# A change to a kernel

A Trainium2 kernel in Tile. Each change is traced through the code before it is run; then its result is given, and at the end why.

## The inputs

From the reference program:

~~~python
D_MODEL = 1024
BATCH = 1
SEQ = 256
DEPTH = 2
HEAD_DIM = 64
N_MIXERS = 2
DSW_GROUPS = ((128, 1), (512, 4), (2048, 16))
DSW_N_GROUPS = len(DSW_GROUPS)
DSW_HEADS_PER_GROUP = D_MODEL // (2 * HEAD_DIM)
DSW_HEADS = DSW_N_GROUPS * DSW_HEADS_PER_GROUP
DSW_OUT_WIDTH = DSW_HEADS_PER_GROUP * HEAD_DIM
MOBA_HEADS = D_MODEL // HEAD_DIM
MOBA_BLOCK = 256
MOBA_TOPK = 3
MOBA_Q_CHUNK = 32
D_FF = 4 * D_MODEL
REL_BUCKETS = 32
REL_MAX_DISTANCE = 2048
BIAS_HEADS = max(DSW_HEADS, MOBA_HEADS)
N_A_LAYERS = (DEPTH + 1) // 2
N_B_LAYERS = DEPTH // 2
EPS = 1e-6
NEG = -1e30
SCALE = HEAD_DIM ** -0.5
CTX_LEN = 256
GRID_W = 64
ROPE_THETA = 10000.0
QBLK = 128
A_HEADS = (D_MODEL // 2) // HEAD_DIM
A_KV_HEADS = A_HEADS // 4
A_WIDTH = A_HEADS * HEAD_DIM
B_WIDTH = D_MODEL - A_WIDTH
CONV_WIDTH = 31
AB_IN = A_WIDTH + 2 * A_KV_HEADS * HEAD_DIM + 2 * B_WIDTH
C_HEADS = (D_MODEL // 2) // HEAD_DIM
C_KV_HEADS = C_HEADS // 4
C_WIDTH = C_HEADS * HEAD_DIM
WINDOW = 128
def setup_inputs(seed=0):
    out = dict(first_inputs(seed))
    for name, value in second_inputs(seed + 1).items():
        if name != "x":
            out[name + "_2"] = value
    return out
def setup_inputs(seed=0):
    import zlib
    import numpy as np
    out = dict(_drawn_inputs(seed))
    spreads = {}
    factors = {'norm_mix': 4.647,
     'norm_ffn': 3.232,
     'a_q_gain': 8.0,
     'a_k_gain': 8.0,
     'b_q_gain': 8.0,
     'b_k_gain': 8.0,
     'ctx_2': 3.723,
     'mod_b_2': 2.802,
     'ln1_g_2': 8.0,
     'ln2_g_2': 5.759,
     'q_norm_a_2': 8.0,
     'k_norm_a_2': 8.0,
     'conv_b_2': 8.0,
     'conv_ln_g_2': 8.0,
     'conv_ln_b_2': 8.0,
     'q_norm_c_2': 8.0,
     'k_norm_c_2': 22.826,
     'sink_c_2': 8.0,
     'pool_scale_2': 8.0,
     'rt_grp_b_2': 8.0,
     'rt_exp_b_2': 8.0}
    for name, (base, spread) in spreads.items():
        noise = np.random.default_rng([zlib.crc32(name.encode()), seed]).standard_normal(out[name].shape)
        drawn = base * np.exp(spread * noise) if base else spread * noise
        out[name] = jnp.asarray(drawn.astype(out[name].dtype))
    for name, factor in factors.items():
        out[name] = (out[name] * factor).astype(out[name].dtype)
    return out
~~~

## The kernel

This version passes the check below. Parts that the changes do not touch are left out, as marked.

~~~python
import heapq
import math
from contextlib import ExitStack
import numpy as np
import concourse.bass as bass
import concourse.tile as tile
from concourse import mybir
F32 = mybir.dt.float32
F32R = mybir.dt.float32r
I32 = mybir.dt.int32
AF = mybir.ActivationFunctionType
OP = mybir.AluOpType
# ... lines 13 to 18 left out
HD = 64
NE = 32
RING = 5
SPLITS = 4
# ... lines 23 to 102 left out
def body(tc, d, dump=None):
    nc = tc.nc
    es = ExitStack()
    with es:
        const = es.enter_context(tc.tile_pool(name="const", bufs=1))
        small = es.enter_context(tc.tile_pool(name="small", bufs=4))
# ... lines 109 to 111 left out
        ring = es.enter_context(tc.tile_pool(name="ring", bufs=RING))
# ... lines 113 to 125 left out
        epsc = const.tile([128, 1], F32, name="epsc")
        nc.vector.memset(epsc, EPS)
# ... lines 128 to 130 left out
        def defer(n, fn):
            seq[0] += 1
            heapq.heappush(due, (clock[0] + n, seq[0], fn))
# ... lines 134 to 146 left out
        def turn_later(key, n, fn):
            there.add(key)
            turns[key] = fn
            defer(n, lambda: turn_now(key))
# ... lines 151 to 162 left out
        def pump():
            while len(units) < len(plan):
                src, extra = plan[len(units)]
                pool = next((p for p in free if free[p] > 0 and (extra or p is ring)), None)
# ... lines 167 to 172 left out
                else:
                    n, nk = src.shape[1], src.shape[0] // 128
                    v = t[:, :nk * n].rearrange("p (k n) -> p k n", k=nk)
                    nc.sync.dma_start(v, src.rearrange("(k p) n -> p k n", p=128))
                units.append(v)
                owner.append(pool)
        def consumed(j):
# ... lines 180 to 187 stand in the diff
                self.hold = False
                self.held = 0
                for _ in range(n):
                    self.emit()
            def resume(self, n=SPLITS):
                for _ in range(min(n, self.held)):
                    self.held -= 1
                    self.emit()
            def emit(self):
                if self.hold:
                    self.held += 1
                    return
                if not self.queue:
                    if self.next in self.skip:
                        self.next += 1
                    if self.next == self.last:
                        return
                    u = units[self.next]
                    nk, n = u.shape[1], u.shape[2]
                    step = min(nk, 1024 // n)
                    self.queue = [(u[:, k:k + step], self.next if k + step == nk else None) for k in range(0, nk, step)]
                    self.next += 1
                w, end = self.queue.pop(0)
                nk, n = w.shape[1], w.shape[2]
                t = self.pool.tile([128, 2048], F32, name="w").bitcast(F32R)
# ... lines 213 to 219 stand in the diff
        def gemm(sp, xs, tiles, specs, psum_of, done, start=True, stop=True, late=False, free=True):
            j0 = sp.pos
            for i, t in enumerate(tiles):
                j = j0
                for c, n, ksubs in specs:
                    ps = psum_of(c, t)
                    nk = sum(len(ks) for ks in ksubs)
                    m = 0
                    for ks in ksubs:
                        for k, (wh, wl) in zip(ks, sp.subs[j]):
                            xh, xl = xs(k, t)
                            first, last = start and m == 0, stop and m == nk - 1
                            nc.tensor.matmul(ps[:, :n], xh, wh, start=first, stop=False)
                            nc.tensor.matmul(ps[:, :n], xh, wl, start=False, stop=False)
                            nc.tensor.matmul(ps[:, :n], xl, wh, start=False, stop=last)
                            m += 1
                        j += 1
                        last_use = free and i == len(tiles) - 1
                        if late:
                            tick()
                        if last_use and not (late and ks is ksubs[-1]):
                            sp.emit()
# ... lines 242 to 244 left out
                    if last_use and late:
                        sp.emit()
            sp.pos = j
        def gemm_all(sp, xs, tiles, n, ksubs, done):
            ps = [acc() for _ in tiles]
            view = lambda i: ps[i][:, :n]
            m, nk = 0, sum(len(ks) for ks in ksubs)
            for ks in ksubs:
                sub = sp.subs[sp.pos]
                sp.pos += 1
                for i, t in enumerate(tiles):
                    for k, (wh, wl) in zip(ks, sub):
                        xh, xl = xs(k, t)
                        nc.tensor.matmul(view(i), xh, wh, start=k == 0, stop=False)
                        nc.tensor.matmul(view(i), xh, wl, start=False, stop=False)
                        nc.tensor.matmul(view(i), xl, wh, start=False, stop=k == nk - 1)
                    tick()
                sp.emit()
            done([view(i) for i in range(len(tiles))])
# ... lines 264 to 269 left out
        def rstd_begin(ss, shape, n):
            sd = small.tile(shape, F32, name="sd")
            nc.scalar.activation(sd, ss, AF.Sqrt, bias=epsc, scale=1.0 / n)
            v = small.tile(shape, F32, name="nv")
            nc.vector.tensor_scalar(v, ss, 1.0 / n, EPS, op0=OP.mult, op1=OP.add)
            def end():
                r = small.tile(shape, F32, name="rstd")
                nc.vector.reciprocal(r, sd)
                nc.vector.tensor_tensor(sd, r, r, op=OP.mult)
                nc.vector.scalar_tensor_tensor(sd, sd, -0.5, v, op0=OP.mult, op1=OP.mult)
                nc.vector.scalar_tensor_tensor(r, sd, 1.5, r, op0=OP.add, op1=OP.mult)
                return r
            return end
        def rstd_of(ss, shape, n):
            return rstd_begin(ss, shape, n)()
        def split_T(ps, hi, lo):
            nc.scalar.activation(hi, ps, AF.Copy)
            nc.vector.tensor_tensor(lo, ps, hi.bitcast(F32), op=OP.subtract)
        class Normed:
            def __init__(self, l, parts=None, wk=None):
                self.l, self.parts, self.wk = l, parts, wk
                self.whole = None
                self.todo = {}
            def steps(self, src, t4, xn=None):
                if xn is None:
                    xn = self.wk.tile([128, D], F32, name="xn", bufs=2)
                ss = small.tile([128, 1], F32, name="ss")
                end = []
                def scale():
                    r = end[0]()
                    nc.scalar.activation(xn[:, 0:512], src[:, 0:512], AF.Copy, scale=r)
                    nc.vector.tensor_scalar(xn[:, 512:], src[:, 512:], r, None, op0=OP.mult)
                    self.todo[t4] = lambda: self.finish(xn, t4)
                return (lambda: nc.scalar.activation(xn, src, AF.Square, accum_out=ss),
                        lambda: end.append(rstd_begin(ss, [128, 1], D)), scale)
            def start(self, src, t4, xn=None, later=None):
                for f in self.steps(src, t4, xn):
                    f()
                if later is not None:
                    defer(later, lambda: self.need(t4))
            def need(self, t4):
                f = self.todo.pop(t4, None)
                if f:
                    f()
            def finish(self, xn, t4):
                s, t = TILES[t4]
                ts = slice(t * 128, (t + 1) * 128)
                for k2 in range(2):
# ... lines 318 to 322 left out
                    for kk in range(4):
# ... lines 324 to 327 left out
                        else:
                            nc.scalar.activation(f[:, kk], p[:, kk], AF.Identity, bias=sh, scale=sc)
                    if s in self.parts:
                        hi, lo = [h[:, 4 * k2:4 * k2 + 4, ts] for h in self.parts[s]]
                        nc.scalar.activation(hi, f, AF.Copy)
                        nc.gpsimd.tensor_tensor(lo, f, hi.bitcast(F32), op=OP.subtract)
            def __call__(self, k, t4):
                self.need(t4)
                s, t = TILES[t4]
                return [h[:, k, t * 128:(t + 1) * 128] for h in self.parts[s]]
        class Gained:
            def __init__(self, pool, gain):
                self.pool, self.gain = pool, gain
                self.hi = pool.tile([128, 8, 256], F32R, name="hi")
                self.lo = pool.tile([128, 8, 256], F32R, name="lo")
                self.ss, self.r, self.todo = {}, {}, {}
            def start(self, t, h, later):
# ... lines 345 to 348 left out
                defer(later, lambda: self.need(t, h))
            def need(self, t, h):
                f = self.todo.pop((t, h), None)
                if f:
                    f()
            def finish(self, src, t, h):
# ... lines 355 to 361 left out
                nc.vector.tensor_tensor(lo, p, hi.bitcast(F32), op=OP.subtract)
                nc.scalar.activation(self.pool.tile([128, 512], F32, name="sq"), src, AF.Square,
                                     accum_out=self.ss[t][:, h:h + 1])
                if h == 1:
                    s = small.tile([128, 1], F32, name="ss")
                    nc.vector.tensor_tensor(s, self.ss[t][:, 0:1], self.ss[t][:, 1:2], op=OP.add)
                    self.r[t] = rstd_of(s, [128, 1], D)
            def __call__(self, k, t):
                self.need(t, k // 4)
# ... lines 371 to 375 left out
        def heads(ap):
            return ap.rearrange("p (h d) -> p h d", d=HD)
        def head_rstd_begin(sq, ps, nh, pre=1.0):
            nc.scalar.activation(sq[:, :nh * HD], ps, AF.Square, scale=pre)
            ss = small.tile([128, 8], F32, name="hss")
            nc.vector.reduce_sum(ss[:, :nh], heads(sq[:, :nh * HD]), axis=AX.X)
            return rstd_begin(ss[:, :nh], [128, nh], HD)
# ... lines 383 to 389 left out
        class Mod:
            def __init__(self, pool, fring):
                self.pool, self.fring = pool, fring
                self.mb = []
                for j in range(2):
                    t = pool.tile([128, 512], F32, name=f"mb{j}")
                    nc.gpsimd.memset(t, 0.0)
                    self.mb.append(t)
                self.list = [(l, n) for l in range(2) for n in range(12)]
                self.i = 0
                self.todo = None
                self.load()
# ... lines 402 to 412 left out
            def step(self):
# ... lines 414 to 427 left out
                defer(4, self.flush)
# ... lines 429 to 451 left out
        def gate_load(wk, l, which, s, c=None):
# ... lines 453 to 472 left out
        class Bias:
            def __init__(self, wk, r0, n):
                self.args = wk, r0, n
                self.b = None
# ... lines 477 to 485 left out
        class Attention:
            def __init__(self, us):
                self.us = us
                self.a = self.i = self.v = 0
# ... lines 490 to 499 left out
            def step(self):
                if self.a < self.i + 3 and self.feed() and self.a < self.i + 3 and self.v == self.i:
                    return True
                last = self.v < self.i
# ... lines 504 to 507 left out
                elif not last:
                    return False
                if last:
# ... lines 511 to 519 left out
        def turn_P(wk, P, n, width=768):
# ... lines 521 to 531 left out
        class Output:
            def __init__(self, wk, parts, k0, t, later=2):
                self.O, self.den = None, small.tile([128, 8], F32, name="den", bufs=4)
                self.wk, self.parts, self.k0, self.t, self.left, self.later = wk, parts, k0, t, 8, later
                self.extra = self.todo = None
# ... lines 537 to 540 left out
            def ready(self):
# ... lines 542 to 546 left out
                rd = small.tile([128, 8], F32, name="rd")
                nc.vector.reciprocal(rd, self.den)
                o = self.wk.tile([128, 512], F32, name="o", bufs=2)
                nc.vector.tensor_tensor(heads(o), heads(self.O), b_(rd[:, :, None], [128, 8, HD]), op=OP.mult)
                self.todo = lambda: self.finish(o)
                defer(self.later, self.need)
            def need(self):
                f, self.todo = self.todo, None
                if f:
                    f()
# ... lines 557 to 565 left out
        class BiasUnit:
            def __init__(self, wk, t, rows_, QT, KT, V, bias, outs):
                self.__dict__.update(wk=wk, t=t, rows=rows_, QT=QT, KT=KT, V=V, bias=bias, outs=outs)
                self.nk = 128 * (t + 1)
            def ok(self):
                return True
            def logits(self):
# ... lines 573 to 577 left out
                self.mx = small.tile([128, 4], F32, name="mx")
                per = 512 // nk
                one = len(self.rows) == 1
                for i0 in range(0, len(flat), per):
# ... lines 582 to 588 left out
                    for i in ([0] if one else range(m)):
                        w = m if one else 1
                        nc.vector.tensor_tensor_reduce(
                            out=self.S3[:, i0 + i:i0 + i + w], in0=p[:, i:i + w], in1=b[:, i0 + i:i0 + i + w, 256 - nk:],
                            scale=1.0, scalar=-3e38 if (not one or i0 == 0) else self.mx[:, 0:1],
# ... lines 594 to 597 left out
                self.nm = small.tile([128, 4], F32, name="nm")
# ... lines 599 to 607 left out
            def values(self):
                nt = self.t + 1
                i = 0
                for r, gs in enumerate(self.rows):
                    o, c = self.outs[r]
                    out = o.psum()[:, c * HD:(c + 1) * HD]
                    last = len(gs) * nt - 1
                    for m, (h, j) in enumerate((h, j) for h in gs for j in range(nt)):
                        nc.tensor.matmul(out, self.PT[:, i * 128:(i + 1) * 128], self.V[:, j, h * HD:(h + 1) * HD],
                                         start=m == 0, stop=m == last)
# ... lines 618 to 620 left out
        def qk_chunk(wk, ps, dst, gain, t, pre):
# ... lines 622 to 624 left out
            nc.vector.tensor_tensor(heads(qn), heads(ps), b_(r[:, :, None], [128, 8, HD]), op=OP.mult)
            def turn():
# ... lines 627 to 629 left out
                nc.scalar.activation(dst[:, :, t * 128:(t + 1) * 128], p.rearrange("p (i t) -> p i t", t=128),
                                     AF.Copy, scale=gain)
            defer(5, turn)
        def attention_layer(name, sp, norm, G, Hg, bias0, gq, gk, mod, after):
            H = G * Hg
            cq = H // 8
            with ExitStack() as ph:
                wk = ph.enter_context(tc.tile_pool(name="wk" + name, bufs=1))
                QT = wk.tile([128, H // 2, 256], F32, name="QT")
                KT = wk.tile([128, H // 2, 256], F32, name="KT")
                V = wk.tile([128, 2, H * HD], F32, name="V")
# ... lines 641 to 646 left out
                def done(i, t, ps):
# ... lines 648 to 650 left out
                    else:
                        nc.scalar.activation(V[:, t, c * 512:(c + 1) * 512], ps, AF.Copy, scale=norm.r[t])
                with tc.tile_pool(name="qk" + name, bufs=1) as qk:
# ... lines 654 to 661 left out
                at = ph.enter_context(tc.tile_pool(name="at" + name, bufs=1))
# ... lines 663 to 673 left out
                def ahead(i):
                    if i % gap == gap - 1:
                        mod.step()
                        sp.resume(1)
                    if i % 4 == 0 and 0 < i // 4 < len(biases) - 1:
                        biases[i // 4 + 1].fetch()
                def last(i, t, ps):
                    done(i, t, ps)
                    if t == 0:
                        att.prime()
                sp.hold = True
                gemm(sp, norm, (0, 1), [(len(order) - 1, 512, K8)], new_acc, last)
                sp.hold = False
                att.run(ahead)
                sp.resume()
                def part(k, t):
                    outs[t, k // 4 * 8].need()
# ... lines 691 to 697 left out
        def ffn(name, sp, norm, mod, after, between=None):
            with ExitStack() as ph:
# ... lines 700 to 702 left out
                def w1(c):
# ... lines 704 to 706 left out
                    def done(_, t, ps):
                        r = wk.tile([128, 512], F32, name="r", bufs=2)
                        nc.scalar.activation(r, ps, AF.Relu, scale=norm.r[t])
# ... lines 710 to 747 left out
        def rope_tables(wk, gain, q, tb=None):
            gr = rows[:, gain:gain + HD]
            if q:
                g = wk.tile([128, HD], F32, name=f"gain{gain}")
                nc.vector.tensor_scalar(g, gr, HD ** -0.5, None, op0=OP.mult)
                gr = g
            if tb is None:
                tb = wk.tile([128, 2, 2, HD], F32, name=f"rtab{gain}")
# ... lines 756 to 760 left out
        def rotate(wk, q3, nh, tab, dst, s, t):
            tb, gr = tab
            if s:
                nc.vector.tensor_tensor(dst, q3, b_(gr[:, None, :], [128, nh, HD]), op=OP.mult)
                return
            b3 = heads(wk.tile([128, 512], F32, name="qb", bufs=2)[:, :nh * HD])
            nc.vector.tensor_tensor(b3[:, :, 0:32], q3[:, :, 32:64], b_(tb[:, t, None, 1, 0:32], [128, nh, 32]), op=OP.mult)
            nc.vector.tensor_tensor(b3[:, :, 32:64], q3[:, :, 0:32], b_(tb[:, t, None, 1, 32:64], [128, nh, 32]), op=OP.mult)
            nc.vector.tensor_tensor(dst, q3, b_(tb[:, t, None, 0], [128, nh, HD]), op=OP.mult)
            nc.vector.tensor_tensor(dst, dst, b3, op=OP.add)
        def gqa_q(wk, ps, tab, QT, t4, later):
            s, t = TILES[t4]
            qn = wk.tile([128, 512], F32, name="qn", bufs=2)
            qr = wk.tile([128, 4, 2, HD], F32, name="qr", bufs=2)
            end = head_rstd_begin(qr.rearrange("p i j d -> p (i j d)"), ps, 8)
            nc.scalar.activation(qn, ps, AF.Copy)
            def norm():
                nc.vector.tensor_tensor(heads(qn), heads(qn), b_(end()[:, :, None], [128, 8, HD]), op=OP.mult)
                rotate(wk, heads(qn), 8, tab, qr.rearrange("p i j d -> p j i d"), s, t)
                def turn():
                    p = trp()
                    for i in range(4):
                        nc.tensor.transpose(p[:, i * 128:(i + 1) * 128], qr[:, i].rearrange("p j d -> p (j d)"), ident)
                    nc.scalar.activation(QT[:, :, t * 128:(t + 1) * 128], p.rearrange("p (i t) -> p i t", t=128), AF.Copy)
                turn_later(("q", t4), later, turn)
            defer(1, norm)
# ... lines 787 to 793 stand in the diff
                nc.scalar.activation(qn[:, i * 128:(i + 1) * 128], ps[i][:, 0:128], AF.Copy)
                nc.scalar.activation(V[:, j0 + i], ps[i][:, 128:256], AF.Copy)
            ss = small.tile([128, 8], F32, name="hss")[:, :2 * n]
            nc.vector.reduce_sum(ss, heads(sq[:, :n * 128]), axis=AX.X)
            end = rstd_begin(ss, [128, 2 * n], HD)
            def norm():
                r = end()
                for i, t4 in enumerate(tiles):
                    q3 = heads(qn[:, i * 128:(i + 1) * 128])
                    nc.vector.tensor_tensor(q3, q3, b_(r[:, 2 * i:2 * i + 2, None], [128, 2, HD]), op=OP.mult)
                    rotate(wk, q3, 2, tab, kr[:, i], *TILES[t4])
                def turn():
                    p = trp()
                    for i in range(n):
                        nc.tensor.transpose(p[:, i * 128:(i + 1) * 128], kr[:, i].rearrange("p h d -> p (h d)"), ident)
                    nc.scalar.activation(KT[:, j0 * 128:(j0 + n) * 128], p[:, :n * 128], AF.Copy)
                turn_later(("k", tiles[0]), later, turn)
            defer(1, norm)
        class GqaUnit:
            def __init__(self, wk, t4, hs, QT, KT, V, nkt, out, band=None, sink=None, low=None, keys=()):
                self.__dict__.update(wk=wk, t4=t4, hs=hs, QT=QT, KT=KT, V=V, nkt=nkt, out=out, band=band, sink=sink, low=low)
                self.needs = [("q", t4), *keys]
                self.t = TILES[t4][1]
            def ok(self):
                return all(k in there and k not in turns for k in self.needs)
            def logits(self):
# ... lines 820 to 826 left out
                mx = small.tile([128, 4], F32, name="mx")
                self.src = p
                if self.band is not None:
                    h = self.hs[0]
                    nc.vector.tensor_tensor_reduce(out=self.P, in0=p, in1=self.band, scale=1.0, scalar=self.sink[:, h:h + 1],
# ... lines 832 to 834 left out
                else:
                    nc.vector.reduce_max(mx[:, :n], p[:, :n * nk].rearrange("p (g k) -> p g k", k=nk), axis=AX.X)
                    self.nm = small.tile([128, 4], F32, name="nm")[:, :n]
# ... lines 838 to 845 left out
            def values(self):
                for i, h in enumerate(self.hs):
                    for j in range(self.nkt):
                        m = i * self.nkt + j
                        nc.tensor.matmul(self.out.psum()[:, h * HD:(h + 1) * HD], self.PT[:, m * 128:(m + 1) * 128],
                                         self.V[:, j, (h // 4) * HD:(h // 4 + 1) * HD], start=j == 0, stop=j == self.nkt - 1)
                    self.out.ready()
        class Spare:
            def __init__(self, **share):
                self.queue = {e: [] for e in share}
                self.share = share
                self.credit = {e: 0.0 for e in share}
# ... lines 858 to 868 left out
        def gated_out(sp, wk, parts, tiles, c, gates, after, ks=K8):
            def done(_, t4, ps):
# ... lines 871 to 873 left out
                dst = streams[s][:, t, c * 512:(c + 1) * 512]
                (nc.vector if c else nc.gpsimd).tensor_tensor(dst, dst, g, op=OP.add)
                after(t4)
            gemm(sp, parts, tiles, [(c, 512, ks)], new_acc, done, late=c == 1)
# ... lines 878 to 883 left out
        class MixerAB:
            CHUNKS = {"gate": (1280, 512), "a": (768, 512), "kv": (512, 256), "q": (0, 512)}
            def __init__(self, es):
                self.es = es
                wk = self.wk = es.enter_context(tc.tile_pool(name="ab", bufs=1, side="right"))
                self.tq, self.tk = rope_tables(wk, R_QA, True), rope_tables(wk, R_KA, False)
                self.QT = {1: wk.tile([128, 4, 256], F32, name="QTc")}
                self.KT = wk.tile([128, 512], F32, name="KT")
                self.V = wk.tile([128, 4, 128], F32, name="V")
                self.y, self.GT, self.turned, self.halves = {}, {}, [0, 0], [0, 0]
                self.normable, self.normed = [], set()
                self.gone = set()
                self.parts_ = {}
                self.att = None
                self.spare = Spare(vector=0, gpsimd=0)
                on_tick.append(self.beside)
            def beside(self, dt):
# ... lines 901 to 903 left out
                for s in [s for s in self.normable if s in self.gone]:
                    self.normable.remove(s)
                    for t in range(2):
                        defer(1 + 2 * t, lambda s=s, t=t: self.lnorm_in(s, t))
# ... lines 908 to 912 left out
            def project(self, sp, norm, what, tiles, qk=None):
                n = self.CHUNKS[what][1]
                if what == "kv":
                    gemm_all(sp, norm, tiles, n, K8W,
                             lambda ps: gqa_kv(qk, ps, tiles, self.tk, self.KT, self.V, 0 if tiles[0] == 2 else 2, 5))
                else:
                    gemm(sp, norm, tiles, [(0, n, K8)], new_acc, lambda c, t4, ps: getattr(self, what)(t4, ps, qk))
            def plane(self, s, t):
                return self.y[s][:, 2 * t:2 * t + 2].rearrange("p k t -> p (k t)")
            def gate(self, t4, ps, _):
# ... lines 923 to 926 left out
            def a(self, t4, ps, _):
# ... lines 928 to 943 left out
                defer(3, turn)
# ... lines 945 to 949 left out
            def tap(self, s, k, e, j):
                w = cols[:, C_CW + 31 * k + j:C_CW + 31 * k + j + 1]
                v, g = self.y[s][:, k], self.GT[s][:, k, j:j + 256]
                if j == 0:
                    nc.scalar.activation(v, g, AF.Identity, scale=w, bias=col(C_CB + k))
                elif e == "vector":
                    nc.vector.scalar_tensor_tensor(v, g, w, v, op0=OP.mult, op1=OP.add)
                else:
                    m = self.wk.tile([128, 256], F32, name="tap", bufs=4)
                    nc.scalar.activation(m, g, AF.Copy, scale=w)
# ... lines 960 to 969 left out
            def half(self, s):
                self.halves[s] += 1
                if self.halves[s] == 2:
                    self.normable.append(s)
            def lnorm_in(self, s, t):
# ... lines 975 to 978 left out
                sm = small.tile([128, 1], F32, name="ysm")
                nc.scalar.activation(yt, p, AF.Copy, accum_out=sm)
                nm = small.tile([128, 1], F32, name="ynm")
                nc.vector.tensor_scalar(nm, sm, -1.0 / 512, None, op0=OP.mult)
                ss = small.tile([128, 1], F32, name="ss")
                nc.scalar.activation(p, yt, AF.Square, bias=nm, accum_out=ss)
                end = rstd_begin(ss, [128, 1], 512)
                def scale():
                    nc.vector.tensor_scalar(yt, yt, nm, end(), op0=OP.add, op1=OP.mult)
                    defer(2, lambda: self.lnorm_out(s, t, yt))
                defer(4, scale)
            def lnorm_out(self, s, t, yt):
# ... lines 991 to 994 left out
                for k in range(4):
                    nc.scalar.activation(q[:, k], p[:, k * 128:(k + 1) * 128], AF.Silu, bias=col(C_LB + k), scale=col(C_LG + k))
# ... lines 997 to 999 left out
                nc.gpsimd.tensor_tensor(lo[:, 4:8, ts], q, hi[:, 4:8, ts].bitcast(F32), op=OP.subtract)
                self.normed.add((s, t))
            def run(self, sp, norm, norms_done):
# ... lines 1003 to 1014 left out
                for _ in range(FILL):
# ... lines 1016 to 1019 left out
                with tc.tile_pool(name="qx", bufs=1, side="right") as qk:
                    self.project(sp, norm, "kv", (0, 1), qk)
                    sp.hold = True
                    self.project(sp, norm, "q", (0, 1), qk)
                    sp.hold = False
                    wait_for(lambda: ("q", 1) in there and not turns)
                sp.resume()
                gates = [gate_load(at, 0, 0, s, 0) for s in range(2)]
                def parts(k, t4):
                    s, t = TILES[t4]
                    if k < 4:
                        wait_for(lambda: not outs[t4].left)
                        outs[t4].need()
# ... lines 1033 to 1041 left out
        class MixerCD:
            def __init__(self, hold, rings):
                self.hold, self.rings = hold, rings
                self.norm = Normed(1)
            def tables(self):
                self.tq = rope_tables(self.hold, R_QC, True)
                self.tk = rope_tables(self.hold, R_KC, False, rope.rearrange("p t (a d) -> p t a d", a=2))
            def begin(self, combine):
                norm, tiles = self.norm, (0, 1, 2, 3)
                there.clear()
                norm.whole = [big(n, [128, 8, 256]).bitcast(F32) for n in ("lo0", "lo1")]
                xn = [big(n, [128, 2, D]).bitcast(F32) for n in ("hi0", "hi1")]
                norm.parts = {0: [self.rings[1].tile([128, 2048], F32, name="w").bitcast(F32R).rearrange("p (k t) -> p k t", k=8)
# ... lines 1055 to 1078 stand in the diff
                with ExitStack() as inner:
                    wk = inner.enter_context(tc.tile_pool(name="wkcd", bufs=1))
                    at = inner.enter_context(tc.tile_pool(name="atcd", bufs=1))
                    pl = inner.enter_context(tc.tile_pool(name="plcd", bufs=1, side="right"))
                    QT = wk.tile([128, 4, 256], F32, name="QT")
                    KT = wk.tile([128, 512], F32, name="KT")
                    V = wk.tile([128, 4, 128], F32, name="V")
                    U = wk.tile([128, 2, 512], F32, name="U")
# ... lines 1087 to 1098 left out
                    for t4 in range(2):
                        o = outs[t4] = Output(at, out_parts, 0, t4)
                        low = small.tile([128, 8], F32, name="low", bufs=2)
                        def with_sink(o=o, low=low):
                            e = small.tile([128, 8], F32, name="es_")
# ... lines 1104 to 1114 left out
                    def keys(tiles, j0):
                        ps = []
                        w = units[end_moe[0] + 2]
                        for t4 in tiles:
                            norm.need(t4)
                            p = acc()[:, 0:256]
                            s, t = TILES[t4]
                            for k in range(8):
                                nc.tensor.matmul(p, norm.whole[s][:, k, t * 128:(t + 1) * 128], w[:, k], start=k == 0, stop=k == 7)
                                if k % 4 == 3:
                                    tick()
                            ps.append(p)
# ... lines 1127 to 1140 stand in the diff
                    on_tick.append(beside)
                    gemm(sp, norm, (0, 1), [(1, 512, K8)], new_acc,
                         lambda c, t4, ps: nc.scalar.activation(U[:, t4], ps, AF.Copy))
                    left = [4]
                    def pooled(g):
                        p = acc()
                        for tt in range(2):
                            nc.tensor.matmul(p[:, 0:256], U[:, tt, g * 128:(g + 1) * 128], pm[:, tt, g],
# ... lines 1149 to 1151 left out
                        def second():
# ... lines 1153 to 1155 left out
                            nc.scalar.activation(hi[:, 4 + g], p2, AF.Copy, scale=col(C_PS + g))
                            nc.vector.scalar_tensor_tensor(lo[:, 4 + g], p2, col(C_PS + g), hi[:, 4 + g].bitcast(F32),
                                                           op0=OP.mult, op1=OP.subtract)
                            left[0] -= 1
                        defer(1, second)
# ... lines 1161 to 1163 left out
                    def parts(k, t4):
                        if k < 4:
                            wait_for(lambda: not outs[t4].left)
                            outs[t4].need()
# ... lines 1168 to 1175 left out
        class Route:
            def __init__(self, l, order, hold, right):
                self.l, self.order, self.hold, self.right = l, order, hold, right
                NT = self.NT = len(order)
                rk = self.rk = right.enter_context(tc.tile_pool(name=f"rk{l}", bufs=1, side="right"))
                T = lambda shape, name, dt=F32: rk.tile([128, NT] + shape, dt, name=name)
                self.lg, self.em, self.o1, self.o2, self.c = T([36], "lg"), T([32], "em"), T([32], "o1"), T([32], "o2"), T([32], "c")
                self.f, self.gm, self.l1, self.l2 = T([1], "f"), T([1], "gm"), T([1], "l1"), T([1], "l2")
                self.M = T([32], "M", F32R)
                self.slot = hold.tile([128, NT, NE], F32, name=f"slot{l}")
                self.wt = hold.tile([128, NT, NE, 2], F32R, name=f"wt{l}")
                self.run = hold.tile([128, NE], F32, name=f"run{l}")
                self.before = hold.tile([128, NE], F32, name=f"before{l}")
                self.none = hold.tile([128, 1], F32, name=f"none{l}")
                nc.vector.memset(self.none, 0.0)
                self.over = hold.tile([128, 1], I32, name=f"over{l}")
                self.H, self.ss, self.placed = {}, {}, []
                for t4 in order:
                    self.square(t4, 0)
# ... lines 1195 to 1197 left out
            def square(self, t4, c):
                if c == 0:
                    self.ss[t4] = small.tile([128, 2], F32, name="rss")
                q = self.rk.tile([128, 512], F32, name="sq")
                nc.scalar.activation(q, self.src(t4)[:, c * 512:(c + 1) * 512], AF.Square, accum_out=self.ss[t4][:, c:c + 1])
            def start(self, t4):
                self.square(t4, 1)
                s = small.tile([128, 1], F32, name="ss")
# ... lines 1206 to 1208 left out
                nc.scalar.activation(xn[:, 0:512], self.src(t4)[:, 0:512], AF.Copy, scale=r)
                nc.vector.tensor_scalar(xn[:, 512:], self.src(t4)[:, 512:], r, None, op0=OP.mult)
                defer(6, lambda: self.turn(t4, xn))
            def turn(self, t4, xn):
                s, l = TILES[t4][0], self.l
                hT = self.rk.tile([128, 8, 128], F32, name="hT", bufs=2)
                for k2 in range(2):
# ... lines 1216 to 1218 left out
                    for kk in range(4):
# ... lines 1220 to 1223 left out
                        else:
                            nc.scalar.activation(hT[:, k], p[:, kk], AF.Identity, bias=sh, scale=sc)
                defer(2, lambda: self.logits(t4, hT))
            def logits(self, t4, hT):
# ... lines 1228 to 1233 left out
                for h2 in range(2):
                    defer(1 + h2, lambda h2=h2: self.back(t4, h2, hT))
                defer(4, lambda: self.place(t4))
# ... lines 1237 to 1274 left out
            def weights(self):
                NT, T = self.NT, lambda shape, name: self.rk.tile([128, self.NT] + shape, F32, name=name)
                ge, e2, gs = T([4], "ge"), T([1], "e2"), T([1], "gs")
                nc.vector.tensor_tensor(ge, self.lg[:, :, 0:4], b_(self.gm, [128, NT, 4]), op=OP.subtract)
                nc.vector.tensor_tensor(e2, self.l2, self.l1, op=OP.subtract)
# ... lines 1280 to 1290 left out
                nc.vector.tensor_tensor(self.wt[:, :, :, 1], o1, self.wt[:, :, :, 0].bitcast(F32), op=OP.subtract)
            def windows(self, wk):
# ... lines 1293 to 1307 left out
                nc.vector.tensor_tensor(self.before, self.run, nw, op=OP.subtract)
# ... lines 1309 to 1311 left out
            def pick(self, wk, i):
# ... lines 1313 to 1329 left out
                nc.vector.tensor_tensor(win, win, i, op=OP.subtract)
# ... lines 1331 to 1340 left out
        def moe(l, route, u0, rings, during, tail):
            NT, order = route.NT, route.order
            with ExitStack() as ph:
                free.update(rings)
# ... lines 1345 to 1347 left out
                class Side:
                    units = 12
                    def __init__(self, slots, w):
                        self.w = w
                        self.P = wk.tile([128, NT, 128], F32R, name="P", bufs=2)
                        nc.vector.tensor_tensor(self.P.rearrange("p t (a s) -> p t a s", a=2),
                                                b_(iota1[:, None, None, :], [128, NT, 2, 64]),
                                                b_(slots[:, :, :, None] if slots.shape[2] == 2 else slots[:, :, None, :],
                                                   [128, NT, 2, 64]), op=OP.is_equal)
# ... lines 1357 to 1430 left out
                            for a in range(2):
                                nc.tensor.matmul(p[self.rows(a)], self.hT[:, k, self.rows(a)], units[v + a][:, k],
                                                 start=k == 0, stop=k == 3)
                        for a in range(2):
                            consumed(v + a)
                        s = slice(n * 512, (n + 1) * 512)
                        split_T(p, self.Y[0][:, s], self.Y[1][:, s])
# ... lines 1438 to 1453 stand in the diff
                        for a in range(2):
                            nc.tensor.matmul(p[self.rows(a), 0:n], x(a), w[:, a * n:(a + 1) * n], **edge)
                    def project(self, m, u):
                        p = acc()
                        for k0 in range(2):
                            for k in range(4):
                                self.columns(p, lambda a: self.XT[:, 4 * k0 + k, self.rows(a)], self.row(u, 2 * m + k0, k), 256,
# ... lines 1461 to 1498 left out
                cur, prev = side(0), None
# ... lines 1500 to 1511 left out
                for i, j in enumerate(jobs):
                    loop = jobs[i] == ("extra" if EXTRA[l] else OVER)
                    nxt = side(jobs[i + 1]) if i + 1 < len(jobs) and not loop else None
                    for m in range(2):
                        cur.act(m, cur.project(m, u))
                        if prev:
                            for t4 in order[m * half:(m + 1) * half]:
                                prev.combine(t4)
# ... lines 1520 to 1533 left out
                    prev, cur = cur, nxt
                    if loop:
                        for t4 in order:
                            prev.combine(t4)
                        total = nc.values_load(route.over[0:1, 0:1], min_val=0, max_val=NT * 4)
                        with tc.If(total > 0, preferred_fallthrough_block=False), \
                                tc.tile_pool(name=f"ov{l}", bufs=1) as ok:
                            at = ok.tile([128, 1], F32, name="at")
                            nc.vector.memset(at, float(EXTRA[l]))
                            with tc.For_i(0, total):
# ... lines 1544 to 1546 left out
                                s.first_half()
                                for m in range(2):
                                    s.act(m, s.project(m, e))
                                s.hidden_T()
                                for n in range(2):
                                    s.down(n, e)
                                for t4 in order:
                                    s.combine(t4)
# ... lines 1555 to 1561 stand in the diff
            plan.append((v, extra))
        def chunk(w, c0, n=512):
            nk = w.shape[0] // 128
            step = min(nk, 2048 // n)
            for k in range(0, nk, step):
                put(w[k * 128:(k + step) * 128, c0:c0 + n])
        def plan_attention(w_qkv, w_o, cq):
            for c in range(cq):
# ... lines 1570 to 1618 left out
        end_moe = [plan_moe(0)]
# ... lines 1620 to 1624 left out
        end_cd = len(plan)
        end_moe.append(plan_moe(1))
# ... lines 1627 to 1635 left out
        def first_block(spool, nb, between, later):
            with ExitStack() as ph:
                es_mod = ph.enter_context(ExitStack())
                mp = es_mod.enter_context(tc.tile_pool(name="modp", bufs=1, side="right"))
                fring = es_mod.enter_context(tc.tile_pool(name="fring", bufs=2, side="right"))
# ... lines 1641 to 1649 left out
                for j in range(4):
                    nc.vector.tensor_scalar(gains2[:, j:j + 1], col(C_AQ + j), 1.0 if j % 2 else HD ** -0.5, None, op0=OP.mult)
                nc.gpsimd.memset(cs, 0.0)
                for h in range(2):
                    cur.need(0, h)
                sp = later["sp"] = Splits(spool, 0, end_ab)
                mod = Mod(mp, fring)
                def vectors():
                    with tc.tile_pool(name="bias", bufs=1) as bk:
# ... lines 1659 to 1662 left out
                defer(4, conditions)
                defer(12, vectors)
# ... lines 1665 to 1687 left out
        def run():
            nonlocal streams, rope, rtw, tri_r, ones_r
            with ExitStack() as ph:
                nb = ph.enter_context(tc.tile_pool(name="nb", bufs=1))
# ... lines 1692 to 1696 left out
                spool = es_sp.enter_context(tc.tile_pool(name="spab", bufs=SPLITS))
                pools["nb"] = nb
                later = {}
                def between(c):
                    nonlocal rope, rtw, tri_r, ones_r
                    sp = later["sp"]
                    if c == 0:
                        hold = pools["hold"] = es_hold.enter_context(tc.tile_pool(name="hold", bufs=1, side="right"))
                        C = later["C"] = hold.tile([128, 2, D], F32, name="C")
                        nc.gpsimd.dma_start(C, d["ctx"].rearrange("(t p) n -> p t n", p=128))
                        rope = hold.tile([128, 2, 128], F32, name="rope")
                        nc.gpsimd.dma_start(rope, d["rope"])
                        rtw = hold.tile([128, 2, 8, 36], F32, name="rtw")
                        nc.gpsimd.dma_start(rtw, d["rtw"].rearrange("l (k p) n -> p l k n", p=128))
                        both = hold.tile([128, 256], F32R, name="both")
# ... lines 1712 to 1716 left out
                        for i, t4 in enumerate((2, 3)):
                            defer(8 + 8 * i, lambda t4=t4: norm.start(C[:, t4 - 2], t4, later=3))
                    if c in BETWEEN:
                        if c == 3:
                            later["qk"] = es_q.enter_context(tc.tile_pool(name="qc", bufs=1, side="right"))
# ... lines 1722 to 1724 left out
                    if c == 6:
                        assert not any(k[0] in ("q", "k") for k in turns)
                        es_q.close()
                        later["norm"].wk = es_wn.enter_context(tc.tile_pool(name="wnx", bufs=1, side="right"))
# ... lines 1729 to 1731 left out
                hold, sp, norm = pools["hold"], later["sp"], later["norm"]
# ... lines 1733 to 1735 left out
                with ExitStack() as right:
                    with tc.tile_pool(name="gpab", bufs=1) as gp:
                        gates = [gate_load(gp, 0, 0, s, 1) for s in range(2)]
                        route = Route(0, order, hold, right)
# ... lines 1740 to 1745 left out
                    with es_ring:
                        rings = {es_ring.enter_context(tc.tile_pool(name=f"ring{n}", bufs=n)): n for n in RING2[0]}
                        cd = MixerCD(hold, list(rings))
                        moe(0, route, end_ab, rings, cd.tables, cd.begin)
# ... lines 1750 to 1753 left out
                        def rest(sp, parts, tiles):
                            with tc.tile_pool(name="gpcd", bufs=1) as gp:
                                gates = [gate_load(gp, 1, 0, 0, 1)]
                                route = Route(1, tiles, hold, right)
                                gated_out(sp, gp, parts, tiles, 1, gates, route.start, KP)
                            return route
                        route = cd.run(rest)
                if see(7):
                    drain()
# ... lines 1763 to 1769 stand in the diff
        rope = rtw = tri_r = ones_r = None
        pools = {}
        def big(name, shape):
            n, s = name[:2], name[2]
            return pools["hold"].tile(shape, F32R, name=name) if s == "1" else pools["nb"].tile(shape, F32R, name=n)
        run()
def kernel(**inputs):
# ... lines 1777 to 1787 left out
~~~

## The check

Each version is built for the chip and then run in the instruction-level simulator with its race detector on. The run must end, and the outputs must be finite and agree with the reference within bounds. A version can fail by a data race, a semaphore race, a deadlock, NaN or inf, wrong values, a read of memory that it has not written, or a refusal by the build. The simulator fills memory that was never written with NaN and refuses most reads of bytes that still belong to an earlier tile. Tile gives a tile its slot at its first write; tiles of one tag take their slots in the order in which the code first writes them, while other ready work may be reordered; a deadlock over slots is found when the kernel is built.

## Change 1, to the kernel above

~~~diff
--- before.py
+++ after.py
@@ -180,8 +180,8 @@
             free[owner[j]] += 1
             pump()
         class Splits:
-            def __init__(self, pool, first, last, n=SPLITS, skip=()):
-                self.pool, self.next, self.last, self.skip = pool, first, last, skip
+            def __init__(self, pool, first, last, n=SPLITS, skip=(), engine=nc.vector):
+                self.pool, self.next, self.last, self.skip, self.engine = pool, first, last, skip, engine
                 self.queue = []
                 self.subs = []
                 self.pos = 0
@@ -213,7 +213,7 @@
                 wh = t[:, :nk * n].rearrange("p (k n) -> p k n", k=nk)
                 wl = t[:, 1024:1024 + nk * n].rearrange("p (k n) -> p k n", k=nk)
                 nc.scalar.activation(wh, w, AF.Copy)
-                nc.vector.tensor_tensor(wl, w, wh.bitcast(F32), op=OP.subtract)
+                self.engine.tensor_tensor(wl, w, wh.bitcast(F32), op=OP.subtract)
                 self.subs.append([(wh[:, k], wl[:, k]) for k in range(nk)])
                 if end is not None:
                     consumed(end)
@@ -787,7 +787,7 @@
         def gqa_kv(wk, ps, tiles, tab, KT, V, j0, later):
             n = len(tiles)
             qn = wk.tile([128, 512], F32, name="qn", bufs=2)
-            kr = wk.tile([128, 4, 2, HD], F32, name="kr")
+            kr = wk.tile([128, 2, 2, HD], F32, name="kr", bufs=2)
             sq = kr.rearrange("p n h d -> p (n h d)")
             for i in range(n):
                 nc.scalar.activation(sq[:, i * 128:(i + 1) * 128], ps[i][:, 0:128], AF.Square)
@@ -1055,24 +1055,19 @@
                                   for _ in range(2)]}
                 st = {t4: norm.steps(streams[TILES[t4][0]][:, TILES[t4][1]], t4, xn[TILES[t4][0]][:, TILES[t4][1]]) for t4 in tiles}
                 square, root, scale = [lambda t4, i=i: st[t4][i]() for i in range(3)]
-                combine(0)
-                square(0)
-                combine(1)
-                root(0)
-                square(1)
-                scale(0)
-                combine(2)
-                root(1)
-                square(2)
-                scale(1)
-                norm.need(0)
-                self.sp = Splits(self.rings[0], end_moe[0], end_cd, 2, skip=(end_moe[0] + 2,))
-                combine(3)
-                root(2)
-                square(3)
-                norm.need(1)
-                scale(2)
-                root(3)
+                sp = self.sp = Splits(self.rings[0], end_moe[0], end_cd, 4, skip=(end_moe[0] + 2,), engine=nc.gpsimd)
+                sp.engine = nc.vector
+                warm = small.tile([128, 1], F32, name="sd")
+                nc.scalar.activation(warm, epsc, AF.Sqrt)
+                for t4 in tiles:
+                    combine(t4, 0, nc.gpsimd if t4 > 1 else nc.vector)
+                    if t4:
+                        scale(t4 - 1)
+                    combine(t4, 1, nc.vector)
+                    square(t4)
+                    if t4 == 1:
+                        norm.need(0)
+                    root(t4)
                 self.last = lambda: scale(3)
             def run(self, rest):
                 norm, sp = self.norm, self.sp
@@ -1127,14 +1122,17 @@
                         if tiles[0] == 2:
                             consumed(end_moe[0] + 2)
                         gqa_kv(at, ps, tiles, self.tk, KT, V, j0, 5)
-                    for _ in range(2):
-                        sp.emit()
+                    sp.hold = True
+                    defer(2, lambda: norm.need(1))
+                    defer(3, self.last)
                     queries(0)
-                    self.last()
-                    norm.need(2)
+                    defer(2, lambda: norm.need(2))
+                    defer(4, lambda: norm.need(3))
                     queries(1)
                     keys((0, 1), 2)
                     keys((2, 3), 0)
+                    sp.hold = False
+                    sp.resume()
                     pm = big("hi1", [128, 2, 4, 256]).bitcast(F32)
                     nc.gpsimd.dma_start(pm, d["poolm"])
                     beside = lambda dt: att.step()
@@ -1438,16 +1436,16 @@
                     def back(self, p, t4, n):
                         for i in range(2):
                             nc.tensor.matmul(p, self.PT[:, t4], self.Y[i][:, n * 512:(n + 1) * 512], start=i == 0, stop=i == 1)
-                    def combine(self, t4, end=False):
+                    def combine(self, t4, halves=(0, 1), add=nc.gpsimd):
                         s, t = TILES[t4]
-                        for n in range(2):
+                        for n in halves:
                             c = slice(n * 512, (n + 1) * 512)
                             p = acc()
                             self.back(p, t4, n)
                             g = wr.tile([128, 512], F32, name="tm", bufs=2)
                             nc.vector.tensor_tensor(g, p, gates[s][:, c], op=OP.mult)
                             dst = streams[s][:, t, c]
-                            (nc.vector if end and n else nc.gpsimd).tensor_tensor(dst, dst, g, op=OP.add)
+                            add.tensor_tensor(dst, dst, g, op=OP.add)
                 class Half(Side):
                     units = 6
                     def columns(self, p, x, w, n, **edge):
@@ -1555,7 +1553,7 @@
                                 nc.vector.tensor_scalar(at, at, 1.0, None, op0=OP.add)
                         prev, cur = None, side(jobs[i + 1])
                         cur.first_half()
-                tail(lambda t4: prev.combine(t4, True))
+                tail(lambda t4, n, add: prev.combine(t4, (n,), add))
                 for p in rings:
                     del free[p]
         def put(v, extra=False):
@@ -1763,7 +1761,8 @@
                     return
                 def store(combine):
                     for t4 in range(2):
-                        combine(t4)
+                        combine(t4, 0, nc.gpsimd)
+                        combine(t4, 1, nc.vector)
                         nc.sync.dma_start(d["out"][t4 * 128:(t4 + 1) * 128], X[:, t4])
                 with tc.tile_pool(name="ringm", bufs=RING2[1]) as ring2:
                     moe(1, route, end_cd, {ring2: RING2[1]}, lambda: None, store)
~~~

### Trace

1. The diff in order.
- `Splits.__init__` gains `engine=nc.vector` and stores it.
- `emit` issues the low-half subtraction on `self.engine`; tag "w" is unchanged.
- `kr` goes from [128,4,2,HD] with one buffer to [128,2,2,HD] with `bufs=2`.
- `begin` builds `Splits` before any combine, with four emits on GpSimd, then sets the engine back to vector. It adds a Sqrt into `warm` (small, tag "sd") and reorders combine, square, root, scale and need.
- `run` drops two emits, holds `sp` across queries and keys, defers `need(1)`, `self.last`, `need(2)`, `need(3)`, then resumes.
- `combine` takes `halves` and `add`; the `tail` lambda and `store` follow.

2. Engine operand. `self.engine` is set in the tuple assignment before `for _ in range(n): self.emit()`, so the first emit finds it. On GpSimd the call has output `wl` (F32R, SBUF ring tile), input `w` (a unit loaded by `nc.sync.dma_start`, hence SBUF) and `wh` bitcast. The Trainium skill states that GpSimd cannot touch PSUM, and no operand here is in PSUM. `Normed.finish` already runs `nc.gpsimd.tensor_tensor(lo, f, hi.bitcast(F32), ...)` into an F32R part. After the constructor, `sp.engine = nc.vector` covers later emits. Legal.

3. Is "w" in `rings[0]` deep enough for four live tiles before any combine? The old order made two in `begin` and two at the start of `run`, all before the first `queries`, which is their first reader. Four were therefore already live together, while `norm.parts` holds its two in `rings[1]`. Earlier expert units in that ring were read by matmuls issued before `tail`: the printed combine reads only `self.PT` and `self.Y`. Those reads do not depend on the new writes, so the slot waits end.

4. Are the units present? A unit of [128, 4, 512] has `step = min(4, 1024 // 512) = 2`, giving two sub-tiles. Four emits use units `end_moe[0]` and `+1`; `+2` is the skipped key unit. `pump` fills `ring` (RING = 5) as expert units are consumed, and plan entries without `extra` go only there. The DMAs for the first five mixer units do not wait on the combines. Each finished unit calls `consumed(end)` and frees a slot. No cycle arises.

5. Hold accounting. Under `hold`, `emit` adds to `held`. The body of `queries` is left out. The four sub-tiles cover one K8 pass of 512 columns, and both query calls need them, so freeing belongs to the second call: four held emits. `resume()` runs `min(4, held) = 4` after `sp.hold = False`, giving `subs` 4 to 7 (units +3 and +4, with +2 skipped). The following `gemm(sp, norm, (0, 1), [(1, 512, K8)], ...)` indexes exactly four. The reused slots had their last readers in `queries(1)`, already issued. The supply meets the demand.

6. `begin` by hand.
- t4=0: combine halves 0 and 1 on vector, square(0), root(0).
- t4=1: combine half 0, `scale(0)` (calls `end[0]`, set by root(0), and sets `todo[0]`), combine half 1, square(1), `need(0)`, root(1).
- t4=2: half 0 on gpsimd, scale(1), half 1 on vector, square(2), root(2).
- t4=3: scale(2) in the middle, then square(3), root(3).

Each square reads the whole of `src` after both adds, and Tile orders those reads across engines. `self.last` keeps scale(3), whose `end` list is filled.

7. Could `need(3)` run before scale(3) has set `todo[3]`, leaving `norm.whole` unwritten? `self.last` is due at clock+3; the deferred `need(3)` is due at a later clock plus 4, so the heap pops it afterwards. The explicit path is `keys((2, 3), 0)`, which calls `norm.need(t4)`. Before it, `keys((0, 1), 2)` ticks at k=3 and k=7 for two tiles, four ticks, besides any in `queries`. The body of `tick` is left out; with one clock unit a tick, due 3 has passed by then. `need(1)` is also called by `norm.__call__` in `queries(1)`, with `todo[1]` set at t4=2 in `begin`. Tile 2 is set at t4=3. The order closes on those four ticks at the latest.

8. Small tags "sd", "nv" and "ss", four buffers each. `warm` is written and never read, so its "sd" slot frees after the activation. From root(3) to scale(3), one "sd" and one "nv" stay open; each query's `norm` is deferred by one tick. That gives at most three open, and every closing instruction precedes a fifth first write. The "ss" tiles are first written in square order 0 to 3 and read by the roots. `epsc` is memset at the start, so the warm-up reads written bytes.

9. `kr`. Callers pass two tiles: `keys((0, 1), 2)`, `keys((2, 3), 0)`, and in MixerAB `0 if tiles[0] == 2 else 2` against a `V` of four blocks, which leaves no room for more than two. Columns reach 2×128 = 256 = 2·2·64. Indices `kr[:, i]` stop at 1. Bytes per partition: 512×4 = 2048 before, 2×256×4 = 2048 now. Space is unchanged, and a second key set need not wait for the first turn.

10. `pm = big("hi1", ...)` takes the slot of `xn[1]`. Its last readers are the finishes of tiles 2 and 3, which `keys((2, 3), 0)` forces before `pm` is issued. The DMA's write is therefore ordered after those reads through the tile release.

11. Deferred finishes now fall in the ticks of `queries`. Their PSUM tile differs from the open accumulator, and two live tiles never share a bank, so `start` flags cannot clear the wrong bits. At most two key accumulators are open. The accumulator count is left out, but `gemm_all` likewise holds two accumulators open across `tick()`.

12. `combine`. Remaining callers use defaults `(0, 1)` and gpsimd. The lambda passes `(n,)`, iterable. In the vector add, `dst` and `g` are SBUF at partition 0; `p` in PSUM is read only by the vector multiply, a single PSUM input. `store` adds both halves before its DMA reads `X[:, t4]`. Names resolve: `nc` is a closure variable in both class bodies.

13. Weighing. No step gave a fault. The riskiest new access is the read of tile 3 of `norm.whole` in `keys((2, 3), 0)` after the deferred `self.last`; it is closed at the latest by `if k % 4 == 3: tick()` in the preceding `keys((0, 1), 2)`. Second is the held emit count, resting on the unseen `queries`. The forecast is that the version passes.

Verdict before the run: it passes the check (chance of passing: 85 in 100).

### Result

The version passed the check.

## Why change 1 passed

A near version deadlocked:

~~~text
DeadlockException: Deadlock detected!
Tile kr_12552 (needed by I-12553, InstActivation from kernel.py::793) is waiting for a slot of tag 'kr' (without tag= or offset=, a tile's tag is its name) of pool 'atcd' (bufs=1); all of that tag's slots are held by kr_12495.
Tile w_12571 (needed by I-12572, InstDMACopy from kernel.py::176) is waiting for a slot of tag 'w' (without tag= or offset=, a tile's tag is its name) of pool 'ring' (bufs=5); all of that tag's slots are held by w_12078, w_12080, w_12164, w_12172, w_12549.
If the tiles on a line above must be live at the same time, raise bufs= for their tag or give some of them another tag.
  line 1783, in kernel: with tile.TileContext(nc) as tc:
~~~

From that version to this one:

~~~diff
--- before.py
+++ after.py
@@ -788,5 +788,5 @@
             n = len(tiles)
             qn = wk.tile([128, 512], F32, name="qn", bufs=2)
-            kr = wk.tile([128, 4, 2, HD], F32, name="kr")
+            kr = wk.tile([128, 2, 2, HD], F32, name="kr", bufs=2)
             sq = kr.rearrange("p n h d -> p (n h d)")
             for i in range(n):
~~~

The easiest place to break is `kr` across two back-to-back key passes. `gqa_kv` ends with `defer(1, norm)`, and `norm` ends with `turn_later(("k", tiles[0]), later, turn)` with `later` 5, so the transposes reading the first `kr` come six ticks on, if a tick is one clock unit (the body of `tick` is left out). `keys((2, 3), 0)` gives only four before its own `gqa_kv` writes the next `kr`.

The change also holds splits: `sp.resume()` now stands after both key passes. The likely cycle with one buffer: the second `kr` activation waits for the first turn; the resumed split activations stand behind it on ScalarE; the next `gemm` needs those splits; the first turn stands behind that `gemm`'s matmuls on TensorE.

The near run shows the first link: `kr_12552` waits, the one slot of tag 'kr' in 'atcd' held by `kr_12495`, while `w_12571` waits for one of the five 'ring' slots. The link through splits and TensorE is not named by the message. Only `kr = wk.tile([128, 2, 2, HD], F32, name="kr", bufs=2)` differs: the second activation gets its own slot. The rule, from the message, is that tiles of one tag that must be live together need as many `bufs`, or another tag.

The original passed with one buffer; there no hold delayed these splits behind the key passes, likely what protected it.

On a chip. No chip run of this version is shown, and a pass in the simulator leaves that open.

The trace in hindsight. The forecast was right, and step 9 touched the deciding line ("a second key set need not wait for the first turn"), but without counting 1 + 5 = 6 ticks against four, or joining it to the hold of step 5.

Step 9 is false in "which leaves no room for more than two": with `j0` 0, `V` has four blocks; only `j0` 2 leaves two.

Step 3 is false in "the printed combine reads only `self.PT` and `self.Y`": it also reads `gates[s][:, c]` and `dst`, none of them ring units.

Steps 5, 7, 8 and 11 rest on left-out lines (`queries`, `tick`, the accumulators); the pass settles only that no fault came of them in the simulator, not their counts.

To carry over. When a change holds work back past two calls that share a one-buffer tag, count the ticks until the first tile's deferred reader is issued, and see whether that reader stands behind work which the second tile's write now blocks.
